# A change to a kernel

A Trainium2 kernel in raw Bass. Each change is traced through the code before it is run; then its result is given, and at the end why.

## The inputs

From the reference program:

~~~python
D_MODEL = 1024
BATCH = 1
SEQ = 1024
DEPTH = 1
DEC_BATCH = 8
DEC_SEQ = 8
PAST_LEN = 4096
PAGE_SIZE = 128
MLA_HEADS = 8
NOPE_DIM = 64
ROPE_DIM = 32
V_DIM = 64
Q_LORA = 384
KV_LORA = 256
MLA_WIDTH = MLA_HEADS * V_DIM
MLA_SCALE = (NOPE_DIM + ROPE_DIM) ** -0.5
ROPE_THETA = 10000.0
Q_BLOCK = 128
CONV_DIM = D_MODEL // 2
CONV_WIDTH = 3
MEM_LEN = 256
X_HEADS = 4
X_HEAD_DIM = 128
X_WIDTH = X_HEADS * X_HEAD_DIM
X_SCALE = X_HEAD_DIM ** -0.5
N_BRANCH = 3
NORM_EPS = 1e-6
DEEPNORM_ALPHA = (2 * DEPTH) ** 0.25
DEEPNORM_BETA = (8 * DEPTH) ** -0.25
NEG_INF = -1e30
SPLIT_SIZES = (Q_LORA, KV_LORA, ROPE_DIM, MLA_WIDTH,
               CONV_DIM, CONV_DIM, CONV_DIM, CONV_DIM,
               X_WIDTH, X_WIDTH, N_BRANCH * D_MODEL)
IN_COLS = int(sum(SPLIT_SIZES))
SPLIT_POINTS = tuple(int(v) for v in np.cumsum(SPLIT_SIZES)[:-1])
kernel_name = "hybrid_mla_shortconv_memxattn_step"
~~~

The reference program's inputs, by name, type and shape:

~~~text
x_prompt: float32 [1, 1024, 1024]
x_sample: float32 [8, 8, 1024]
mem_prompt: float32 [1, 256, 1024]
cache_ckv: float32 [1, 320, 128, 256]
cache_kr: float32 [1, 320, 128, 32]
cache_conv: float32 [1, 8, 2, 512]
cache_mem_k: float32 [1, 8, 256, 4, 128]
cache_mem_v: float32 [1, 8, 256, 4, 128]
page_table: int32 [8, 32]
w_in: float32 [1, 1024, 7328]
q_norm_g: float32 [1, 384]
kv_norm_g: float32 [1, 256]
w_uq: float32 [1, 384, 768]
w_uk: float32 [1, 256, 8, 64]
w_uv: float32 [1, 256, 8, 64]
conv_w: float32 [1, 3, 512]
w_mk: float32 [1, 1024, 512]
w_mv: float32 [1, 1024, 512]
w_p_mla: float32 [1, 512, 1024]
w_p_conv: float32 [1, 512, 1024]
w_p_x: float32 [1, 512, 1024]
w_o: float32 [1, 1024, 1024]
ln_g: float32 [1, 1024]
ln_b: float32 [1, 1024]
~~~

## The kernel

This version passes the check below. Parts that the changes do not touch are left out, as marked.

~~~python
from contextlib import ExitStack
import numpy as np
import concourse.bass as bass
from concourse import mybir
F32 = mybir.dt.float32
F32R = mybir.dt.float32r
I32 = mybir.dt.int32
ALU = mybir.AluOpType
ACT = mybir.ActivationFunctionType
AX = mybir.AxisListType.X
P = 128
BANK = 512
# ... lines 13 to 15 left out
SEQ, DECB, DECS, MEM = 1024, 8, 8, 256
CONV_W = 3
NS = DECB * DECS
T = SEQ + NS
# ... lines 20 to 55 left out
class Map:
    def __init__(self, nc, at):
        self.nc, self.at = nc, at
    def __call__(self, name, shape, dt=F32):
        n = 4
        for s in shape[1:]:
            n *= s
        t = self.nc.alloc_sbuf_tensor_at(name, shape, dt, offset=self.at)
# ... lines 64 to 112 left out
        sem = lambda n: k["sem"]("p1_" + n)
# ... lines 114 to 421 left out
        sem = lambda n: k["sem"]("p2_" + n)
# ... lines 423 to 611 left out
def prompt_attention(nc, ps, a, k, at):
# ... lines 613 to 617 left out
    PR, PT, LAG = 8, 4, 3
# ... lines 619 to 640 left out
    ring = []
    for g in range(NB + LAG):
        ring += chunks(g - LAG)[:2] + turns(g) + chunks(g - LAG)[2:]
    place = {r: p for p, r in enumerate(ring)}
    chunk_no = {r: c for c, r in enumerate([r for r in ring if r[0] == "chunk"])}
    turn_no = {r: c for c, r in enumerate([r for r in ring if r[0] == "turn"])}
# ... lines 647 to 652 left out
    with ExitStack() as c:
        sem = lambda n: k["sem"]("p3_" + n)
# ... lines 655 to 660 left out
        def wait_out(eng, item):
            if item[0] == "turn":
                eng.wait_ge(lo_done, turn_no[item] + 1)
            else:
                eng.wait_ge((pt_act, pt_dve)[chunk_no[item] % 2], chunk_no[item] // 2 + 1)
# ... lines 666 to 680 left out
        def _(pe):
            def turn(item):
                _, n, part = item
                p = place[item]
                if p >= 2:
                    wait_out(pe, ring[p - 2])
# ... lines 687 to 691 left out
            def turn_probs(item):
                _, g, m = item
                p = place[item]
                wait_out(pe, ring[p - 2])
# ... lines 696 to 790 left out
                if g < NB:
                    exp(2 * g)
                for item in turns(g):
                    high(item)
                for item in mine[1:]:
                    keep(item)
                if g > LAG:
                    keep_low(g - LAG - 1)
        @block.vector
        def _(dve):
            def lower(item):
                dve.wait_ge(hi_done, turn_no[item] + 1)
                src, hi, lo = turn_ends(item)
                dve.tensor_tensor(lo, src, f32(hi), ALU.subtract).then_inc(lo_done, 1)
            def keep(item):
                c = chunk_no[item]
                dve.wait_ge(turned, place[item] + 1)
                if c >= PT:
                    dve.wait_ge(valued, c - PT + 1)
                src, dst = chunk_ends(item)
                dve.tensor_copy(dst, src).then_inc(pt_dve, 1)
            def row_max(n):
                w, b = (units[n][1] + 1) * P, 2 * (n % 2)
                dve.wait_ge(scored, n + 1)
                if n >= PR:
                    dve.wait_ge(exped, n - PR + 1)
                src = ps[:, b:b + n_chunks(n), :].rearrange("p b w -> p (b w)")
                dve.tensor_reduce(nmax[:, n % PR:n % PR + 1], src[:, 0:w], AX, ALU.max, negate=True).then_inc(maxed, 1)
            def recip(n):
                dve.wait_ge(exped, n + 1)
                if n >= PR:
                    dve.wait_ge(normed, n - PR + 1)
                dve.reciprocal(rec[:, n % PR:n % PR + 1], tot[:, n % PR:n % PR + 1]).then_inc(recd, 1)
            def join(g):
                h, j = blocks[g]
                q0 = 0 if j else P
                out = k["y_mla"][(h % 2) * VD:(h % 2 + 1) * VD, h // 2, j * QB:(j + 1) * QB]
                dve.wait_ge(low_done, g + 1)
                if q0:
                    dve.tensor_copy(out[:, 0:q0], ps[0:VD, 6 + g % 2, 0:q0])
                dve.tensor_tensor(out[:, q0:QB], ps[0:VD, 6 + g % 2, q0:QB], low[:, g % 2, q0:QB],
                                  ALU.add).then_inc(y_done, 1)
            for g in range(NB + LAG + 1):
                mine = [item for item in chunks(g - LAG) if chunk_no[item] % 2 == 1]
                if 1 <= g <= NB:
                    recip(2 * g - 2)
                if g < NB:
                    row_max(2 * g)
                for item in mine[:1]:
                    keep(item)
                if 1 <= g <= NB:
                    recip(2 * g - 1)
                if g < NB:
                    row_max(2 * g + 1)
                for item in turns(g):
                    lower(item)
                for item in mine[1:]:
                    keep(item)
                if g > LAG:
                    join(g - LAG - 1)
        @block.gpsimd
        def _(pool):
            for n in range(NU):
                w = (units[n][1] + 1) * P
                pool.wait_ge(recd, n + 1)
                nc.gpsimd.tensor_scalar(pr[:, n % PR, 0:w], pr[:, n % PR, 0:w], rec[:, n % PR:n % PR + 1], None,
                                        ALU.mult).then_inc(normed, 1)
G = NPAGES // 4
NG = DECB * G
S, LAG, AHEAD, NAT, NSC, RAWR, IN_FLIGHT = 4, G, 6, G + 11, G + 4, 8, 4
def decode_space(nc, k, at):
    e = {}
    m = Map(nc, at)
    e["qlat"], e["qrope"] = m("p5_qlat", [P, CT, DECB, H * DECS]), m("p5_qrope", [P, DECB, H * DECS])
    e["mask"] = m("p5_mask", [H * DECS, DECB, NS])
    e["pages"], e["rows"] = m("p5_pages", [P, DECB * NPAGES], I32), m("p5_rows", [P, NG], I32)
    e["row_in"] = m("p5_row_in", [P, 1])
    e["raw_r"] = m("p5_rawr", [P, RAWR, 4 * ROPE])
    e["raw_r_end"] = m.at
    e["end"] = k["top"] + 4 * QT * H * QK - 16 * NAT * KVL
# ... lines 871 to 880 stand in the diff
    m = Map(nc, k["keys_at"])
    e["kT"], e["rT"] = m("p5_kT", [P, 2 * S, 4, KVL // 32, 32]), m("p5_rT", [P, 2 * S, 4, 32])
    return e
KEYS_EARLY = (7, 11, 15, 19, 23, 27, 32, 32)
# ... lines 885 to 899 stand in the diff
    s = n % NAT
    wait_pages(dve, e, n)
    return dve.transpose(e["kT"][:, key_slot(n)].rearrange("p a d w -> p (a d w)"),
                         e["raw_c"][:, s].rearrange("p a c -> p (a c)"))
def turn_rotary(dve, e, n):
    for x in (n, n + 1):
        wait_rotary(dve, e, x)
    s, x = n % RAWR, key_slot(n)
    return dve.transpose(e["rT"][:, x:x + 2].rearrange("p x a w -> p (x a w)"),
                         e["raw_r"][:, s:s + 2, :].rearrange("p x w -> p (x w)"))
def load_queries(sp, k, e, b):
    for i in range(4):
        sp.dma_start(e["q_rows"][32 * i:32 * (i + 1), b % 2, :, :], k["q_kept"][b]).then_inc(e["q_in"][b % 2], 16)
def gather_pages(nc, a, e, n):
    x = n - IN_FLIGHT
    if x >= 0:
        wait_pages(nc.gpsimd, e, x)
# ... lines 917 to 930 stand in the diff
    for j in range(4):
# ... lines 932 to 938 stand in the diff
                                 bass.IndirectOffsetOnAxis(e["rows"][:, n:n + 1], 0),
                                 bounds_check=32 * a["cache_ckv"].shape[1] - 1).then_inc(e["raw_r_in"][n % RAWR], 16)
def cross_prompt(nc, ps, a, k, at, e, clear_old):
    m = Map(nc, at)
    MT = MEM // P
    mem, memTh = k["mem"], m("p4_memTh", [P, KT, MEM], F32R)
    wuk, qlat, qrope = k["ukv"][:, 0], e["qlat"], e["qrope"]
    w = k["w_mk"], m("p4_w", [P, KT, XW])
    mkv = m("p4_mkv", [P, 2, MT, XW])
    kT = m("p4_kT", [P, XH, MEM])
    PR = 4
    pr, pt = m("p4_pr", [P, PR, MEM]), m("p4_pt", [P, 2, MT, BANK])
    wukT, qsT = m("p5_wukT", [NOPE, H, KVL]), m("p5_qsT", [NOPE, H, NS])
    nmax, tot, rec = m("p4_nmax", [P, PR]), m("p4_tot", [P, PR]), m("p4_rec", [P, PR])
    assert m.at <= k["dec_at"]
    m = Map(nc, e["end"])
    memTl = m("p4_memTl", [P, KT, MEM], F32R)
    wh, wl = m("p4_wh", [P, 2, KT, XW], F32R), m("p4_wl", [P, 2, KT, XW], F32R)
    assert m.at <= TOP - 4 * 2 * CT * H * VD
    KV_BANK, LAT_BANK, KT_BANK = ((7, 4), (5, 6)), (1, 2), (0, 3)
    units = [(4 * b + i, h) for b in range(NPT // 4) for h in range(XH) for i in range(4)]
    NU = len(units)
    k["y_x_rest"] = (*units[NU - 4], 5 + (NU // 4 - 1) % 2)
    with ExitStack() as c:
        sem = lambda n: k["sem"]("p4_" + n)
        w_got, out = sem("w_got"), k["stored"][1]
        got, pages_in, rows_done = sem("got"), sem("pages_in"), sem("rows_done")
        q_turned, q_kept, uk_turned, uk_kept = sem("q_turned"), sem("q_kept"), sem("uk_turned"), sem("uk_kept")
        lat_done, lat_kept = sem("lat_done"), sem("lat_kept")
        turned, kv_done, kv_kept = sem("turned"), sem("kv_done"), sem("kv_kept")
        mh_done, ml_done, wh_done, wk_low, wv_low = (sem("mh_done"), sem("ml_done"), sem("wh_done"), sem("wk_low"),
                                                     sem("wv_low"))
        k_turned, kt_done = sem("k_turned"), sem("kt_done")
        scored, maxed, exped, recd = sem("scored"), sem("maxed"), sem("exped"), sem("recd")
        normed, p_turned, pt_done = sem("normed"), sem("p_turned"), sem("pt_done")
        o_done, y_kept, q_stored = sem("o_done"), sem("y_kept"), sem("q_stored")
        block = c.enter_context(nc.Block())
        @block.sync
        def _(sp):
            sp.dma_start(e["pages"][:, :], a["page_table"].rearrange("(o b) n -> o (b n)", o=1)
                         .broadcast_to((P, DECB * NPAGES))).then_inc(pages_in, 16)
            sp.dma_start(e["row_in"][:, :], a["row_in"]).then_inc(pages_in, 16)
            sp.dma_start(w[1][:, :, :], a["w_mv"][0].rearrange("(t p) n -> p t n", p=P)).then_inc(w_got, 16)
            sp.dma_start(e["mask"][:, :, :], a["new_mask"]).then_inc(got, 16)
            sp.wait_ge(pages_in, 32)
            regs = [sp.alloc_register(f"early_page{j}") for j in range(4)]
            sp.wait_ge(lat_kept, 1)
            for t in range(CT):
                for z in range(4):
                    sp.dma_start(k["q_kept"][:, :, 4 * t + z, :].rearrange("b r w -> r b w"),
                                 qlat[32 * z:32 * (z + 1), t, :, :]).then_inc(q_stored, 16)
            for n in range(1, RAWR, 2):
                load_rotary(sp, a, e, regs, n)
            sp.wait_ge(q_stored, 16 * 4 * CT)
            for b in range(2):
                load_queries(sp, k, e, b)
            sp.wait_ge(kv_kept, 4)
            sp.dma_start(a["new_mem_k"][0, 0].rearrange("(t p) h d -> p t (h d)", p=P), mkv[:, 0]).then_inc(out, 16)
            sp.dma_start(a["new_mem_v"][0, 0].rearrange("(t p) h d -> p t (h d)", p=P), mkv[:, 1]).then_inc(out, 16)
            sp.wait_ge(got, 16)
            sp.wait_ge(out, 32)
        @block.tensor
        def _(pe):
            for t in range(KT):
                for j in range(MT):
                    last = pe.transpose(ps[:, t // 2, (t % 2) * MEM + j * P:(t % 2) * MEM + (j + 1) * P],
                                        mem[:, j, t * P:(t + 1) * P], k["ident"][:, :])
                if t % 2:
                    last.then_inc(turned, 1)
            def memory(kind, low, chunks):
                for t in chunks:
                    if t % 2 == 0:
                        pe.wait_ge(ml_done, 4 if kind else t // 2 + 1)
                    pe.wait_ge(low, t + 1)
                    for n, (x, w) in enumerate(((memTh, wh), (memTh, wl), (memTl, wh))):
                        for j in range(MT):
                            last = pe.matmul(ps[:, KV_BANK[kind][j], :], x[:, t, j * P:(j + 1) * P], w[:, kind, t, :],
                                             start=(t == 0 and n == 0), stop=(t == KT - 1 and n == 2))
                            if t == KT - 1 and n == 2:
                                last.then_inc(kv_done, 1)
# ... lines 1019 to 1128 left out
        def _(dve):
# ... lines 1130 to 1173 left out
            for n in range(NU + 1):
# ... lines 1175 to 1188 left out
                for x in [x for x, behind in enumerate(KEYS_EARLY) if behind == n]:
                    turn_key_group(dve, e, x)
                    if x % 2:
                        turn_rotary(dve, e, x - 1).then_inc(e["keys_done"], 1)
        @block.gpsimd
        def _(pool):
# ... lines 1195 to 1199 left out
            for n in range(0, RAWR, 2):
                gather_rotary(nc, a, e, n)
            pool.wait_ge(kv_done, 4)
            for n in range(NAT):
# ... lines 1204 to 1207 left out
X_PARTS = ((B11, T1, T2), (B21, T3), (B22, T4))
T_ORDER = (T1, T2, T3, T4)
X_BLOCK = 4 * KH * 2 * PW
def load_mem(sp, a, kv, b, done):
    for j, name in enumerate(("cache_mem_k", "cache_mem_v")):
        sp.dma_start(kv[:, j], a[name][0, b].rearrange("(t p) h d -> p t (h d)", p=P)).then_inc(done, 16)
def load_x(sp, k, late, blk, part):
    sp.dma_start(f32(late["x"][blk][part][:, :, :]), k["x_kept"][blk][part]).then_inc(late["x_in"][blk], 16)
def split_high(nc, act, e, n):
    blk = T_ORDER[n]
    hi, lo = e["x"][blk]
    act.wait_ge(e["x_in"][blk], e["x_all"][blk])
    nc.scalar.activation(hi[:, :, :], f32(lo[:, :, :]), ACT.Copy).then_inc(e["t_high"], 1)
def split_low(dve, e, n):
    hi, lo = e["x"][T_ORDER[n]]
    dve.wait_ge(e["t_high"], n + 1)
    dve.tensor_tensor(lo[:, :, :], f32(lo[:, :, :]), f32(hi[:, :, :]), ALU.subtract).then_inc(e["t_low"], 1)
def late_space(nc, k, e, at, dec_at):
    late = {}
    m = Map(nc, k["kv_at"])
    late["kv"] = m("p6_kv_early", [P, KV_EARLY, 2, MEM // P, XW])
    assert m.at <= k["dec_at"]
    m = Map(nc, at)
    late["q"] = m("p6_q", [P, DECB, XH, P // XH])
    assert m.at <= at + 4 * (2 * NT * ROPE + CT * NS + NS + KVL) == dec_at
    m = Map(nc, dec_at)
    late["kv_mid"] = m("p6_kv_mid", [P, KV_MID, 2, MEM // P, XW])
    late["kv_rest"] = m.at
    late["x_at"] = x_at = TOP - 14 * X_BLOCK
    late["x"] = [[Map(nc, x_at + X_AT[blk, part] * X_BLOCK)(f"p7_x{blk}_{part}", [P, KH, 2 * PW], F32R)
                  for part in range(2)] for blk in range(7)]
    x_in = [k["sem"](f"p7_x_in{z}") for z in range(3)]
    late["x_in"] = {blk: x_in[z] for z, part in enumerate(X_PARTS) for blk in part}
    late["x_all"] = {blk: 16 * sum(1 if b in T_ORDER else 2 for b in part) for part in X_PARTS for blk in part}
    late["t_high"], late["t_low"] = k["sem"]("p7_t_high"), k["sem"]("p7_t_low")
    def x_free(blk, part):
        lo = x_at + X_AT[blk, part] * X_BLOCK
        assert e["raw_r_end"] <= lo and lo + X_BLOCK <= e["end"] + 16 * NAT * KVL
        lo -= e["end"]
        slots = range(max(lo, 0) // (16 * KVL), (lo + X_BLOCK - 1) // (16 * KVL) + 1)
        return max(max(n for n in range(NG) if n % NAT == s) for s in slots) + 1
    late["x_free"] = x_free
    return late
def decode_attention(nc, ps, a, k, at, e, late, clear_old):
    R = H * DECS
    HK = BANK // 2
    NB = KVL // 32
    raw_c, raw_r, raw_in, raw_r_in = e["raw_c"], e["raw_r"], e["raw_in"], e["raw_r_in"]
    qlat, qrope, mask, wuv = e["qlat"], e["qrope"], e["mask"], k["ukv"][:, 1]
    q_rows, q_in = e["q_rows"], e["q_in"]
    kT, rT = e["kT"], e["rT"]
    m = Map(nc, at + 8 * S * P * (NB + 1))
    sc, zero = m("p5_sc", [P, NSC, HK]), m("p5_zero", [P, HK])
    sn = m("p5_sn", [R, 2, NS])
    pt = m("p5_pt", [P, 2, 2, 2, P])
    ptn = m("p5_ptn", [NS, 2, R])
    gmax, nmax, mh = m("p5_gmax", [P, 2, G + 2]), m("p5_nmax", [P, 2]), m("p5_mh", [P, 2])
    tots, tot, rec = m("p5_tots", [P, 2, G + 1]), m("p5_tot", [P, 2]), m("p5_rec", [P, 2])
    tlow, tsum = m("p5_tlow", [R, 2]), m("p5_tsum", [R, 2])
    on, pair_id = m("p5_on", [P, KVL]), m("p5_pair_id", [P, R])
    oT = m("p5_oT", [P, CT, H, NS])
    SIDE = 4
    def probs_at(p):
        return 5 + p // 2 % 2, pt[:, p // 2 % 2]
    def acc(b):
        return 0 if b == DECB - 1 else 7
    assert m.at <= k["kv_at"]
    with ExitStack() as c:
        sem = lambda n: k["sem"]("p5_" + n)
        keys_done, scored, s_done = e["keys_done"], sem("scored"), sem("s_done")
        side_turned, side_kept, cleared = sem("side_turned"), sem("side_kept"), sem("cleared")
        upper, shifted, low_max, maxed, exped = (sem("upper"), sem("shifted"), sem("low_max"), sem("maxed"),
                                                 sem("exped"))
        tot_done, tot_shift, tot_sum, rec_low, recd = (sem("tot_done"), sem("tot_shift"), sem("tot_sum"),
                                                       sem("rec_low"), sem("recd"))
        p_turned, pt_done, pv_done = sem("p_turned"), sem("pt_done"), sem("pv_done")
        o_normed, o_turned, o_placed = sem("o_normed"), sem("o_turned"), sem("o_placed")
        y_done, q6_clear = sem("y_done"), sem("q6_clear")
        block = c.enter_context(nc.Block())
        item = lambda b, g: b * (G + 1) + g
# ... lines 1288 to 1296 stand in the diff
                if n % G == 3 and b >= 2:
                    sp.wait_ge(scored, (b - 1) * G // S)
                    load_queries(sp, k, e, b)
                b, late_by = divmod(n - (NG - G - 3), 6)
                if 0 <= b < KV_EARLY and not late_by:
                    load_mem(sp, a, late["kv"][:, b], b, k["kv_early"][b])
            mid = list(range(KV_EARLY, KV_EARLY + KV_MID))
            for blk, part in X_EARLY:
                if mid and late["x_free"](blk, part) > NG - LAG:
                    sp.wait_ge(scored, NG // S)
                    for b in mid:
                        load_mem(sp, a, late["kv_mid"][:, b - KV_EARLY], b, k["kv_early"][b])
                    mid = []
                sp.wait_ge(pv_done, late["x_free"](blk, part))
                load_x(sp, k, late, blk, part)
        @block.tensor
        def _(pe):
            def turn_side(j):
                if j:
                    pe.wait_ge(side_kept, j)
                pe.wait_ge(exped, j * (G + 1) + 1)
                last = pe.transpose(ps[0:NS, SIDE, 0:R], sn[:, j % 2, :], k["ident"][0:R, 0:R])
                if 0 < j < DECB - 1:
                    last = turn_out(j - 1)
                last.then_inc(side_turned, 1)
            def turn_out(b):
                pe.wait_ge(o_normed, b + 1)
                for t in range(CT):
                    last = pe.matmul(ps[:, SIDE, (1 + t) * R:(2 + t) * R], on[:, t * P:(t + 1) * P], pair_id[:, :],
                                     start=True, stop=True)
                return last
            def scores(n, part):
                b, new = n // G, n % G == G - S
                x = key_slot(n)
                cols = lambda i, f: ps[f * R:(f + 1) * R, i, 0:S * 64].rearrange("p (x w a) -> p x a w", x=S, a=2)
                if 0 in part:
                    pe.wait_ge(q_in[b % 2], 64 * (b // 2 + 1))
                    pe.wait_ge(s_done, item(b, n % G))
                    pe.wait_ge(keys_done, n // 2 + 2)
                for d in part:
                    for f in range(2):
                        for i in range(4):
                            rows = slice(32 * i, 32 * (i + 1))
                            pe.matmul(cols(i, f), q_rows[rows, b % 2, d, :],
                                             kT[rows, x:x + S, 2 * f:2 * f + 2, d, :], start=(d == 0), stop=False,
                                             tile_position=(32 * i, f * R))
                if NB - 1 not in part:
                    return
                for f in range(2):
                    for i in range(4):
                        rows = slice(32 * i, 32 * (i + 1))
                        last = pe.matmul(cols(i, f), qrope[rows, b, :], rT[rows, x:x + S, 2 * f:2 * f + 2, :],
                                         start=False, stop=not (new and i == 0 and f == 0),
                                         tile_position=(32 * i, f * R))
                if new:
                    o = ps[0:R, 0, S * 64:S * 64 + NS]
                    for t in range(CT):
                        pe.matmul(o, qlat[:, t, b, :], k["cnT"][:, t, :], start=False, stop=False)
                    last = pe.matmul(o, qrope[0:ROPE, b, :], k["krT"][:, :], start=False, stop=True)
                last.then_inc(scored, 1)
            def turn_probs(p):
                pe.wait_ge(exped, p // G * (G + 1) + 3 + p % G)
                if p >= 4:
                    pe.wait_ge(pt_done, p // 2 - 1)
                for w in range(4):
                    last = pe.transpose(ps[:, probs_at(p)[0], w * P:(w + 1) * P], sc[:, (p + w // 2) % NSC, w % 2:HK:2],
                                        k["ident"][:, :])
                last.then_inc(p_turned, 1)
            def values(n):
                b, g = n // G, n % G
                pe.wait_ge(pt_done, n // 2 + 1)
                to, held = acc(b), probs_at(n - n % 2)[1]
                if g == 0:
                    pe.wait_ge(side_kept, b + 1)
                    if 0 < b < DECB - 1:
                        pe.wait_ge(o_normed, b)
                    pe.matmul(ps[0:R, to, 0:KVL], ptn[:, b % 2, :], k["cn"][:, :], start=True, stop=False)
                for f in range(2):
                    for e in range(2):
                        last = pe.matmul(ps[e * R:(e + 1) * R, to, 0:KVL], held[:, n % 2, f, e * R:(e + 1) * R],
                                         raw_c[:, n % NAT, 2 * e + f, :], start=(g == 0 and f == 0 and e == 1),
# ... lines 1378 to 1383 left out
            for n in range(0, NG, S):
# ... lines 1385 to 1399 left out
            turn_probs(NG - G)
            for p in range(NG - G, NG, 2):
                if p + 2 < NG:
                    turn_probs(p + 2)
                pair(p)
                if p == NG - G:
# ... lines 1406 to 1467 left out
        def _(dve):
            def keys(n):
                if n >= 2 * S:
                    dve.wait_ge(scored, (n - 2 * S) // S + 1)
                turn_key_group(dve, e, n)
                turn_key_group(dve, e, n + 1)
                turn_rotary(dve, e, n).then_inc(keys_done, 1)
            def keys_at(n):
                if n <= S:
                    return ((2 * S, 2 * S + 2), (3 * S,))[n // S]
                return [x for x in (n + AHEAD, n + AHEAD + 2) if x < NG]
            def keep_scores(n):
                b, g = n // G, n % G
                it = item(b, g)
                dve.wait_ge(scored, n // S + 1)
# ... lines 1483 to 1487 left out
                src = ps[:, 0:4, n % S * 64:(n % S + 1) * 64]
                dve.tensor_tensor_reduce(by_row(sc[:, n % NSC, :]), src, by_row(zero[:, :]), 1.0, -3e38, ALU.add, ALU.max,
                                         gmax[:, b % 2, g:g + 1]).then_inc(s_done, 1)
                if g == G - 1:
# ... lines 1492 to 1498 left out
                        dve.wait_ge(p_turned, (b - 2) * G // 2 + 1)
                    dve.tensor_tensor_reduce(sn[:, s, :], ps[0:R, 0, S * 64:S * 64 + NS], mask[:, b, :], 1.0, -3e38,
                                             ALU.add, ALU.max, gmax[0:R, s, G:G + 1]).then_inc(s_done, 1)
                    dve.wait_ge(upper, b + 1)
                    if b >= 2:
                        dve.wait_ge(low_max, b - 1)
                    dve.tensor_copy(gmax[0:R, s, G + 1:G + 2], mh[R:P, s:s + 1]).then_inc(shifted, 1)
                    dve.wait_ge(shifted, b + 1)
                    dve.wait_ge(s_done, it + 1)
                    if b >= 2:
                        dve.wait_ge(exped, (b - 1) * (G + 1))
                    dve.tensor_reduce(nmax[0:R, s:s + 1], gmax[0:R, s, :], AX, ALU.max, negate=True).then_inc(low_max, 1)
                    dve.wait_ge(low_max, b + 1)
                    dve.tensor_copy(nmax[R:P, s:s + 1], nmax[0:R, s:s + 1]).then_inc(maxed, 1)
            def probs(p):
                bank, held = probs_at(p)
                dve.wait_ge(p_turned, p // 2 + 1)
                dve.wait_ge(pv_done, p - 2)
                dve.tensor_copy(held.rearrange("p g f w -> p (g f w)"), ps[:, bank, :]).then_inc(pt_done, 1)
            def total(b):
                s = b % 2
                one = lambda x, lo, hi: x[lo:hi, s:s + 1]
                dve.wait_ge(exped, (b + 1) * (G + 1))
                if b >= 2:
                    dve.wait_ge(tot_shift, b - 1)
                    dve.wait_ge(o_normed, b - 1)
                dve.tensor_reduce(tot[:, s:s + 1], tots[:, s, :], AX, ALU.add).then_inc(tot_done, 1)
                dve.wait_ge(tot_done, b + 1)
                dve.tensor_copy(one(tlow, 0, R), one(tot, R, P)).then_inc(tot_shift, 1)
                dve.wait_ge(tot_shift, b + 1)
                dve.tensor_tensor(one(tsum, 0, R), one(tot, 0, R), one(tlow, 0, R), ALU.add).then_inc(tot_sum, 1)
                dve.wait_ge(tot_sum, b + 1)
                dve.reciprocal(one(rec, 0, R), one(tsum, 0, R)).then_inc(rec_low, 1)
                dve.wait_ge(rec_low, b + 1)
                dve.tensor_copy(one(rec, R, P), one(rec, 0, R)).then_inc(recd, 1)
            def side(j):
                dve.wait_ge(side_turned, j + 1)
                dve.tensor_copy(ptn[:, j % 2, :], ps[0:NS, SIDE, 0:R]).then_inc(side_kept, 1)
            def finish(b):
                dve.wait_ge(pv_done, (b + 1) * G)
                dve.wait_ge(recd, b + 1)
                dve.tensor_scalar(on[:, :], ps[:, acc(b), 0:KVL], rec[:, b % 2:b % 2 + 1], None, ALU.mult).then_inc(o_normed, 1)
            def place_out(b):
                dve.wait_ge(o_turned, b - DECB + 3)
                for to, src in out_cols(b):
                    last = dve.tensor_copy(to, src)
                last.then_inc(o_placed, 1)
            dve.memset(zero[:, :], 0.0)
            dve.tensor_copy(pair_id[0:R, :], k["ident"][0:R, 0:R])
            dve.tensor_copy(pair_id[R:P, :], k["ident"][R:P, R:P])
            dve.memset(tots[:, :, :], 0.0).then_inc(cleared, 1)
            dve.wait_ge(cleared, 1)
            for n in range(0, NG, S):
                p = n - LAG
                if p >= 0 and p % G == S:
                    total(p // G)
                early_keys = keys_at(n)[:1] if n % G == S and n > S else []
                for x in early_keys:
                    keys(x)
                for x in range(n, n + S):
                    keep_scores(x)
                for x in keys_at(n)[len(early_keys):]:
                    keys(x)
            side(DECB - 1)
            for p in range(NG - G, NG, 2):
                probs(p)
                if p == NG - G:
                    finish(DECB - 2)
                if p == NG - G + 2:
                    place_out(DECB - 2)
                if p == NG - G + 4:
                    total(DECB - 1)
            finish(DECB - 1)
            place_out(DECB - 1)
            dve.wait_ge(pv_done, NG)
            q6 = late["q"]
            dve.memset(q6[:, :, :, :], 0.0).then_inc(q6_clear, 1)
            dve.wait_ge(q6_clear, 1)
            for h in range(XH):
                dve.tensor_copy(q6[:, :, h, 0:DECS], k["qx_s"][:, h, :].rearrange("p (b s) -> p b s", s=DECS))
# ... lines 1579 to 1585 stand in the diff
                        gather_pages(nc, a, e, x)
                for x in range(n + AHEAD + S, n + AHEAD + 2 * S):
                    if RAWR <= x < NG:
                        pool.wait_ge(keys_done, (x - RAWR) // 2 + 1)
                        gather_rotary(nc, a, e, x)
            clear_old()
BRANCHES = (2, 0, 1)
def merge_groups():
    groups = []
    for j in (0, 2):
        groups += [("c", 1, j, C_C + j * P), ("h", 1, j, C_H + j * P), ("b", 1, j, C_B + j * P), ("z", 1, j, C_ZC + j * P)]
    for br, z0 in ((2, C_ZX), (0, C_ZM)):
        groups += [("z", br, j, z0 + j * P) for j in (0, 2)]
    for br in BRANCHES:
        groups += [("gate", br, d, C_G + br * D + d * P) for d in range(0, KT, 2)]
    return groups
NGRP, NPROD, NW, RAW, RST = 24, 7, 3, 3, 7
X_OF = (B11, T1, T2, B21, T3, B22, T4)
A11, S1, S2, A12, S3, S4, A22 = range(NPROD)
NQ1 = NGRP * NPROD
NJ = 3 * KT
NQ = NQ1 + NJ
RU1, RU2 = 2 * NGRP, 2 * NGRP + NJ // 2
def merge_space(nc, k, at, late):
    e = dict(late)
    m = Map(nc, at)
    e["slab_at"] = m.at
    m.at += 4 * T
    e["wr_at"] = m.at
    e["wr"] = m("p7_wr", [P, RAW, KH, 2 * P])
    e["w"] = m("p7_w", [P, NW, 2, KH, P], F32R)
    e["rest_at"] = m.at
    e["sums"] = [m("p7_sum0", [P, KH, P])]
    e["s1"], e["p5"], e["u2"] = m("p7_s1", [P, 2, PW]), m("p7_p5", [P, 2, PW]), m("p7_u2", [P, 2, PW])
    e["slots"] = m("p7_slots", [P, RST, 2, PW])
    e["co"] = m("p7_co", [P, 2, T])
    e["sums"].append(m("p7_sum1", [P, KH, P]))
    e["ccT"], e["cw"] = m("p7_ccT", [P, 4, 2 * DECB]), m("p7_cw", [P, CONV_W, 4])
    e["cw_end"] = m.at
    e["st"] = m("p7_st", [P, 4, 2 + 2 * DECB])
    e["pd"] = [m(f"p7_pd{z}", [P, DECB, 2 + DECS]) for z in range(2)]
    assert m.at <= late["x_at"]
    e["pp"] = [Map(nc, k["small_at"])("p7_pp0", [P, 2 + SEQ]), Map(nc, e["slab_at"])("p7_pp1", [P, 2 + SEQ])]
    e["w_got"] = [k["sem"](f"p7_w_in{j}") for j in range(RAW)]
    e["s_done"], e["w_hi"], e["w_lo"] = k["sem"]("p7_s_done"), k["sem"]("p7_w_hi"), k["sem"]("p7_w_lo")
    return e
def raw_unit(a, groups, n):
    if n < RU1:
        col = groups[n // 2][3]
        w = a["w_in"][0][n % 2 * KH * P:(n % 2 + 1) * KH * P, col:col + 2 * P]
    else:
        br, d = BRANCHES[(n - RU1) // 4], (n - RU1) % 4
        w = a[("w_p_mla", "w_p_conv", "w_p_x")[br]][0][:, 2 * d * P:2 * (d + 1) * P]
    return w.rearrange("(t p) c -> p t c", p=P)
def load_raw(sp, a, e, groups, n):
    sp.dma_start(e["wr"][:, n % RAW], raw_unit(a, groups, n)).then_inc(e["w_got"][n % RAW], 16)
def raw_half(e, n, col):
    return e["wr"][:, n % RAW, :, col * P:(col + 1) * P]
def w_source(e, q):
    if q >= NQ1:
        return raw_half(e, RU1 + (q - NQ1) // 2, (q - NQ1) % 2)
    g, i = divmod(q, NPROD)
    if i in (S1, S3):
        return e["sums"][0][:, :, :]
    if i in (S2, S4):
        return e["sums"][1][:, :, :]
    return {A11: raw_half(e, 2 * g, 0), A12: raw_half(e, 2 * g + 1, 0), A22: raw_half(e, 2 * g + 1, 1)}[i]
def wait_raw(eng, e, n):
    eng.wait_ge(e["w_got"][n % RAW], 16 * (n // RAW + 1))
def wait_source(eng, e, q):
    if q >= NQ1:
        wait_raw(eng, e, RU1 + (q - NQ1) // 2)
        return
    g, i = divmod(q, NPROD)
    if i in (A11, A12, A22):
        wait_raw(eng, e, 2 * g + (i != A11))
    else:
        eng.wait_ge(e["s_done"], 4 * g + (S1, S2, S3, S4).index(i) + 1)
def w_high(nc, act, e, q):
    wait_source(act, e, q)
# ... lines 1666 to 1725 left out
        sem = lambda n: k["sem"]("p6_" + n)
# ... lines 1727 to 1883 left out
def merge(nc, ps, a, k, e):
# ... lines 1885 to 1890 left out
    slabs = lambda name, places, shape, dt=F32: [Map(nc, at)(f"{name}{n}", shape, dt) for n, at in enumerate(places)]
# ... lines 1892 to 1899 left out
    ring = slabs("p7_ring", ring_at, [P, T])
# ... lines 1901 to 1925 left out
    slot0 = [4 * sum(n_slots[kind] for kind in kinds[:g]) for g in range(NGRP)]
# ... lines 1927 to 1944 left out
    with ExitStack() as c:
        sem = lambda n: k["sem"]("p7_" + n)
# ... lines 1947 to 1968 left out
        def wait_slot(eng, g, o, second=0):
            s = slot_of(g, o, second)
            if kinds[g] != "gate":
                if s >= RST:
                    eng.wait_ge(used, s - RST + 1)
            elif s < RST:
                eng.wait_ge(used, USED)
            else:
                eng.wait_ge(g_out[s % RST], 16 * (s // RST))
        def wait_gates(eng, places):
            for z in places:
                eng.wait_ge(g_out[z], 16 * sum(s % RST == z for s in range(4 * (NGRP - GATES))))
# ... lines 1981 to 1985 left out
        def wait_dest(eng, g, o):
            if kinds[g] == "c":
                if groups[g][2]:
                    eng.wait_ge(u_out[tile_half(o)[0]], 16)
            else:
                wait_slot(eng, g, o)
        @block.sync
        def _(sp):
# ... lines 1994 to 2005 left out
            def load_gate(p):
# ... lines 2007 to 2011 left out
                if bi < 2:
# ... lines 2013 to 2016 left out
                    sp.dma_start(ring[p % 4][:, :], k["g_kept"][BRANCHES[bi], d]).then_inc(ring_in[p % 4], 16)
# ... lines 2018 to 2279 left out
        def _(dve):
# ... lines 2281 to 2412 left out
            for p in range(NJ):
                bi, d = divmod(p, KT)
                for n, (t0, tn) in enumerate(PIECES):
# ... lines 2416 to 2421 left out
                    else:
                        dve.wait_ge(ring_in[p % 4], 16 * (p // 4 + 1))
                        gate = ring[p % 4][:, t0:t0 + tn]
# ... lines 2425 to 2542 left out
        before = len(sems)
# ... lines 2544 to 2570 left out
_INS = ["x_prompt", "x_sample", "mem_prompt", "cache_ckv", "cache_kr", "cache_conv", "cache_mem_k", "cache_mem_v",
# ... lines 2572 to 2577 left out
def kernel(**inputs):
# ... lines 2579 to 2584 left out
    for name, x in arrays.items():
        a[name] = nc.dram_tensor(name, x.shape, mybir.dt.from_np(x.dtype), kind="ExternalInput").ap()
    for name, shape in _OUTS:
        a[name] = nc.dram_tensor(name, shape, F32, kind="ExternalOutput").ap()
# ... lines 2589 to 2591 left out
~~~

## The check

Each version is built for the chip and then run in the instruction-level simulator with its race detector on. The run must end, and the outputs must be finite and agree with the reference within bounds. A version can fail by a data race, a semaphore race, a deadlock, NaN or inf, wrong values, a read of memory that it has not written, or a refusal by the build. The simulator fills memory that was never written with NaN and refuses most reads of bytes that still belong to an earlier tile.

## Change 1, to the kernel above

~~~diff
--- before.py
+++ after.py
@@ -871,10 +871,10 @@
     assert m.at <= e["end"]
     m = Map(nc, e["end"])
     e["raw_c"] = m("p5_rawc", [P, NAT, 4, KVL])
-    e["raw_in"] = [k["sem"](f"p5_raw_in{j}") for j in range(8)]
+    e["raw_in"] = [k["sem"](f"p5_raw_in{j}") for j in range(5)]
     e["raw_r_in"] = [k["sem"](f"p5_raw_r_in{j}") for j in range(RAWR)]
-    e["direct_in"] = [k["sem"](f"p5_direct_in{j}") for j in range(4)]
-    e["first_r_in"] = [k["sem"](f"p5_first_r_in{j}") for j in range(RAWR // 2)]
+    e["direct_in"] = [k["sem"](f"p5_direct_in{j}") if j % 4 else None for j in range(8)]
+    e["first_r_in"] = k["sem"]("p5_first_r_in")
     e["q_rows"] = Map(nc, k["q_rows_at"])("p5_q_rows", [P, 2, KVL // 32, H * DECS])
     e["q_in"] = [k["sem"](f"p5_q_in{j}") for j in range(2)]
     e["keys_done"] = k["sem"]("p5_keys_done")
@@ -885,15 +885,15 @@
 def key_slot(n):
     return (n + S) % (2 * S)
 def direct(n):
-    return n >= NAT and n % 2 == 1
+    return n >= NAT and n % 4 != 0
 def wait_pages(eng, e, n):
     if direct(n):
-        eng.wait_ge(e["direct_in"][n // 2 % 4], 64 * sum(direct(x) for x in range(n % 8, n + 1, 8)))
+        eng.wait_ge(e["direct_in"][n % 8], 64 * sum(direct(x) for x in range(n % 8, n + 1, 8)))
     else:
-        eng.wait_ge(e["raw_in"][n % 8], 16 * sum(not direct(x) for x in range(n % 8, n + 1, 8)))
+        eng.wait_ge(e["raw_in"][n % 5], 16 * sum(not direct(x) for x in range(n % 5, n + 1, 5)))
 def wait_rotary(eng, e, n):
     if n % 2 and n < RAWR:
-        eng.wait_ge(e["first_r_in"][n // 2], 64)
+        eng.wait_ge(e["first_r_in"], 64 * RAWR // 2)
     else:
         eng.wait_ge(e["raw_r_in"][n % RAWR], 16 * (n // RAWR + (0 if n % 2 else 1)))
 def turn_key_group(dve, e, n):
@@ -917,14 +917,14 @@
     rows_in = a["cache_ckv"].rearrange("o n (p a) c -> (o n p) (a c)", a=4)
     nc.gpsimd.indirect_dma_start(e["raw_c"][:, n % NAT, :, :].rearrange("p a c -> p (a c)"), None, rows_in,
                                  bass.IndirectOffsetOnAxis(e["rows"][:, n:n + 1], 0),
-                                 bounds_check=32 * a["cache_ckv"].shape[1] - 1).then_inc(e["raw_in"][n % 8], 16)
+                                 bounds_check=32 * a["cache_ckv"].shape[1] - 1).then_inc(e["raw_in"][n % 5], 16)
 def load_pages(sp, a, e, regs, n):
     sp.load(regs, e["pages"][0:1, 4 * n:4 * n + 4])
     for j in range(4):
         page = sp.snap(regs[j], min_val=0, max_val=a["cache_ckv"].shape[1] - 1)
         sp.dma_start(e["raw_c"][32 * j:32 * (j + 1), n % NAT, :, :].rearrange("p a c -> p (a c)"),
                      a["cache_ckv"][0, bass.ds(page, 1)].rearrange("o (p a) c -> (o p) (a c)", a=4)
-                     ).then_inc(e["direct_in"][n // 2 % 4], 16)
+                     ).then_inc(e["direct_in"][n % 8], 16)
 def load_rotary(sp, a, e, regs, n):
     s = n % RAWR
     sp.load(regs, e["pages"][0:1, 4 * n:4 * n + 4])
@@ -932,7 +932,7 @@
         page = sp.snap(regs[j], min_val=0, max_val=a["cache_kr"].shape[1] - 1)
         sp.dma_start(e["raw_r"][32 * j:32 * (j + 1), s, :],
                      a["cache_kr"][0, bass.ds(page, 1)].rearrange("o (p a) c -> (o p) (a c)", a=4)
-                     ).then_inc(e["first_r_in"][n // 2], 16)
+                     ).then_inc(e["first_r_in"], 16)
 def gather_rotary(nc, a, e, n):
     rows_in = a["cache_kr"].rearrange("o n (p a) c -> (o n p) (a c)", a=4)
     nc.gpsimd.indirect_dma_start(e["raw_r"][:, n % RAWR, :], None, rows_in,
@@ -1288,9 +1288,10 @@
         @block.sync
         def _(sp):
             regs = [sp.alloc_register(f"page{j}") for j in range(4)]
-            for n in range(RAWR + 1, NG, 2):
-                sp.wait_ge(keys_done, (n - RAWR) // 2 + 1)
-                if n >= NAT:
+            for n in range(RAWR + 1, NG):
+                if n % 2:
+                    sp.wait_ge(keys_done, (n - RAWR) // 2 + 1)
+                if direct(n):
                     sp.wait_ge(pv_done, n - NAT + 1)
                     load_pages(sp, a, e, regs, n)
                 b = n // G
@@ -1579,7 +1580,7 @@
         @block.gpsimd
         def _(pool):
             for n in range(-S, NG, S):
-                for x in range(n + G, n + G + S, 2):
+                for x in range(n + G, n + G + S, 4):
                     if NAT <= x < NG:
                         pool.wait_ge(scored, n // S + 1)
                         pool.wait_ge(pv_done, x - NAT + 1)
~~~

### Trace

1. The diff by hunk.
   - Space: `raw_in` goes from 8 semaphores to 5. `direct_in` becomes a list of 8 with `None` at 0 and 4. `first_r_in` becomes one semaphore.
   - `direct(n)`: from odd n to n % 4 != 0, for n >= NAT. `wait_pages` and `wait_rotary` get new indices and thresholds.
   - `gather_pages`, `load_pages` and `load_rotary`: new semaphore indices for the increments.
   - SP loop of `decode_attention`: visits every n from 9, keeps the `keys_done` wait for odd n only, and loads when `direct(n)`.
   - Pool loop: step 4 instead of 2.

2. Constants. NPAGES = 4096/128 = 32, so G = 8 and NG = 64. S = 4, LAG = 8, AHEAD = 6, NAT = 19, RAWR = 8, IN_FLIGHT = 4. Gathers now cover 0..18 and 20, 24, ..., 60. Direct loads cover 19, 21, 22, 23, 25, 26, 27, 29, 30, 31 and so on. In the Pool loop `x in range(n + G, n + G + S, 4)` yields only n + 8, a multiple of 4, so every page group has exactly one loader.

3. `direct_in` indices. A direct n has n % 8 in {1, 2, 3, 5, 6, 7}, so the `None` entries are never touched. Thresholds: n = 19 sums over 3, 11, 19 and waits for 64; n = 22 sums over 6, 14, 22 and waits for 64; n = 30 waits for 128. Four DMAs of 16 each make 64. The counts match.

4. `raw_in` modulo 5. Index 0 takes 0, 5, 10, 15, 20, 40, 60, so the wait for 20 is 80. Index 4 takes 4, 9, 14, 24, 44, and the wait for 24 is 64, since 19 is direct. Can two gathers on one semaphore be in flight together? Gather n waits for n-4, so gather n-1 waited for n-5; that closes 0..18. For 20, whose predecessor is 15, Pool's own `wait_pages` calls are for 16 and the gathers through 14, none for 15 itself. Gather 20 runs at Pool n = 12 after `pool.wait_ge(scored, n // S + 1)`, which is scored >= 4. `scores(12)` waits for `keys_done` >= 8, and that includes `wait_pages(dve, e, 15)`. For 28 after 18 and 32 after 17, scored >= 6 and >= 7 cover them likewise. Closed. The wait for n-4 never meets a direct group, because n-4 is a multiple of 4 or below 19.

5. `first_r_in`. Loads 1, 3, 5, 7 add 4 × 64 = 256, and every wait asks for `64 * RAWR // 2` = 256, the full total. No partial count is used. The four loads are issued on SP with no wait between them, so the stronger threshold makes no cycle. The later odd groups are counted on `raw_r_in` as before.

6. SP loop side effects. `n % G == 3` selects odd n only, so `load_queries` is not repeated. `divmod(n - 53, 6)` gives remainder 0 at 53 and 59 for b = 0 and 1, both odd, so `load_mem` is not repeated either. Group 22 needs pv_done >= 4, and `keys(22)` comes in the DVE iteration n = 16, so no cycle appears in the printed waits.

7. Slot reuse. Group 30 writes raw_c slot 30 % 19 = 11 after `sp.wait_ge(pv_done, n - NAT + 1)`, pv_done >= 12. `values(11)` is then finished, and group 11's key transposes came before its scores. The bytes are free.

8. Semaphore reuse on `direct_in`. Group n shares a semaphore with n-8. Is the load of n-8 known to be complete when SP issues n? For odd n, `sp.wait_ge(keys_done, (n - RAWR) // 2 + 1)` answers it. At n = 29 the value is 11, which covers key pairs through 20/21, so DVE has waited for page 21. At n = 31 the value is 12, which covers 22/23. At n = 27 it is 10, through 19. Odd groups close.

9. For even direct n that wait is skipped. The first such pair is 22 and 30, both on `direct_in[6]`. Before issuing 30, SP's latest `keys_done` wait is from n = 29, value 11, through group 21. Page 22 belongs to the twelfth pair. What remains is pv_done >= 12.

10. Does pv_done >= 12 imply that page 22 has landed? DVE reaches `keys(22)` through `keys_at(16)` = [22, 24]; `early_keys` is empty since 16 % 8 is 0, so it runs after `keep_scores(16)` to `keep_scores(19)`. On PE, the tail begins at NG - G = 56, which fits the main loop doing values n-8..n-5 in iteration n; values 8..11 then belong to iteration 16. `scores(16)` waits for `keys_done` >= 10, through group 19. Only `scores(20)` waits for 12. `values(11)` waits for `pt_done` >= 6, whose probabilities come from batch 1, groups 8..15; its DVE part, `maxed`, is produced in DVE iteration 12. `values(8)` also waits for `side_kept` and `o_normed` of earlier batches. None of these printed waits contains `keys(22)`. The main PE loop's lines are left out, so its exact interleaving is inferred from the tail.

11. Could the shared SP queue order the two loads? The Trainium skill's DMA page states that completion is not FIFO per issuing engine, and that two DMAs in flight on one semaphore can fill each other's count. So the eight DMAs of groups 22 and 30 can be outstanding together, and DVE's wait for 64 on `direct_in[6]` can be met partly by group 30's increments. The same recurs at 38 after 30: the wait at 37 is 15, through group 29, and pv_done >= 20 concerns `values(19)`. Page 30 is again unobserved.

12. Weighing. Gather counts, rotary totals, slots and bounds close. The exposed place is `direct_in` for even groups: the ordering that odd groups receive from `keys_done` is absent there. A detector would likely report that an increment is unordered with a pending wait on that semaphore, before any stale page shows in the numbers. The forecast is a semaphore race, first at group 30 against the wait for group 22. The remaining doubt is the left-out PE loop.

Verdict before the run: it fails with a semaphore race (chance of passing: 17 in 100).

### Result

The version failed with a semaphore race.

~~~text
SemaphoreRace: SP (I-6265) increments semaphore 199:p5_direct_in6 from 64 to 80 and is not ordered after DVE (I-9343)'s wait for it >= 64, which can be met by SP (I-6076) (incremented it to 16), SP (I-6083) (incremented it to 32), SP (I-6090) (incremented it to 48), SP (I-6097) (incremented it to 64) and also by SP (I-6083) (incremented it to 32), SP (I-6090) (incremented it to 48), SP (I-6097) (incremented it to 64) and this update: on hardware the wait may pass after either.
~~~

## Trying a fix

Steps 9 to 11 found it: on 199:p5_direct_in6, SP (I-6265), group 30's first increment, 64 to 80, is not ordered after DVE (I-9343)'s wait for group 22. Every even direct group needs the `keys_done` bound; dropping `if n % 2:` supplies it to all.

~~~diff
--- before.py
+++ after.py
@@ -1290,6 +1290,5 @@
             regs = [sp.alloc_register(f"page{j}") for j in range(4)]
             for n in range(RAWR + 1, NG):
-                if n % 2:
-                    sp.wait_ge(keys_done, (n - RAWR) // 2 + 1)
+                sp.wait_ge(keys_done, (n - RAWR) // 2 + 1)
                 if direct(n):
                     sp.wait_ge(pv_done, n - NAT + 1)
~~~

At n = 30 SP now waits for `keys_done` >= 12, which follows DVE's waits for pages 22 and 23; each later even group gains the same cover. Group n + 1 asks for the same value, and that key pair needs pages only through n - 7, already issued, so no cycle appears. The modulo 5 gathers and the full 256 on `first_r_in` recount correctly. The remaining risk is a second fault in left-out lines. Chance of passing: 90 in 100.

The patched version passed the check.

The pass confirms that the `keys_done` wait orders the even groups' increments; the patched version was not run on a chip. It cures the fault. It gives up issuing even loads on `pv_done` alone. "Every even direct group needs the `keys_done` bound" is false: 22 and 26 are first on their indices. "already issued" holds for SP's own loads; Pool gathers pages such as 20.

## Why change 1 failed

The deciding rule is in the message, and the Trainium skill's DMA page states it too: two DMAs in flight on one semaphore can fill each other's count, observed on trn2 with stale partitions read. Before change 1 only odd groups were loaded directly, and each of those loads followed a `keys_done` wait. On a chip DVE could pass its wait for group 22 and transpose the slot before all of page 22 has landed; the version was not run on a chip.

The trace in hindsight. The forecast was right, by the right cause; steps 8, 9 and 11 decided it.

Step 10 has one false phrase, "`side_kept` and `o_normed` of earlier batches": `values(8)` waits for `side_kept` >= b + 1 = 2, which is batch 1's own side; only `o_normed` >= 1 is earlier. The finding does not depend on it.

Step 10 inferred the main PE loop from the tail, since those lines are left out. The failing result settles that doubt for this pair, and the patched version's pass agrees with the missing `keys_done` order as the cause.

To carry over. When a change adds DMA loads that skip a consumer wait made for the others, check for each semaphore index whose waits do not all ask for the full total that, before the next load is issued, either the previous load's consumer wait is known to be past or all the increments which that wait counts are known to have arrived; a wait that only frees the buffer slot need not show either.
